# A change to a kernel

A Trainium2 kernel in raw Bass. Each change is traced through the code before it is run; then its result is given, and at the end why.

## The inputs

From the reference program:

~~~python
D_MODEL = 1024
BATCH = 1
SEQ = 256
DEPTH = 2
CTX_LEN = 256
GRID_W = 64
N_MOD = 9
D_FF = 2816
NORM_EPS = 1e-6
RWKV_HEAD = 64
D_RWKV = 3 * D_MODEL // 4
RWKV_HEADS = D_RWKV // RWKV_HEAD
DECAY_RANK = 64
ICLR_RANK = 64
GATE_RANK = 128
DECAY_SCALE = 0.606531
GN_EPS = 64e-5
D_FOURIER = D_MODEL // 4
FOURIER_GROUPS = 4
FOURIER_GROUP = D_FOURIER // FOURIER_GROUPS
D_A_IN = 3 * D_RWKV + DECAY_RANK + ICLR_RANK + GATE_RANK
D_EVEN_IN = D_A_IN + D_FOURIER
D_MIX_EVEN = D_RWKV + D_FOURIER
D_CONV = 3 * D_MODEL // 4
CONV_WIDTH = 31
POOL_WIDTHS = (2, 4, 8, 16)
D_POOL = D_MODEL // 4
POOL_GROUP = D_POOL // len(POOL_WIDTHS)
D_ODD_IN = 2 * D_CONV + D_POOL
D_MIX_ODD = D_CONV + D_POOL
HEAD_DIM = 64
ATTN_GROUPS = ((128, 1), (512, 4), (2048, 16))
N_GROUPS = len(ATTN_GROUPS)
HEADS_PER_GROUP = 6
N_ATTN_HEADS = N_GROUPS * HEADS_PER_GROUP
ATTN_WIDTH = N_ATTN_HEADS * HEAD_DIM
ATTN_OUT_WIDTH = HEADS_PER_GROUP * HEAD_DIM
NUM_BUCKETS = 32
MAX_DISTANCE = 2048
def setup_inputs(seed=0):
    out = dict(first_inputs(seed))
    for name, value in second_inputs(seed + 1).items():
        if name != "x":
            out[name + "_2"] = value
    return out
def setup_inputs(seed=0):
    import zlib
    import numpy as np
    out = dict(_drawn_inputs(seed))
    spreads = {}
    factors = {'ctx': 3.959,
     'c_ctx': 5.756,
     'e_k_k': 7.526,
     'e_gn_w': 7.342,
     'e_gn_b': 28.0,
     'o_conv_b': 8.0,
     'o_cnorm_g': 6.131,
     'o_pool_scale': 4.365,
     'rel_bias_2': 8.0,
     'b_in_2': 8.0}
    for name, (base, spread) in spreads.items():
        noise = np.random.default_rng([zlib.crc32(name.encode()), seed]).standard_normal(out[name].shape)
        drawn = base * np.exp(spread * noise) if base else spread * noise
        out[name] = __import__('jax').numpy.asarray(drawn.astype(out[name].dtype))
    for name, factor in factors.items():
        out[name] = (out[name] * factor).astype(out[name].dtype)
    return out
~~~

## The kernel

This version passes the check below. Parts that the changes do not touch are left out, as marked.

~~~python
from contextlib import ExitStack, contextmanager
import numpy as np
import concourse.bass as bass
from concourse import mybir
F32 = mybir.dt.float32
ALU = mybir.AluOpType
ACT = mybir.ActivationFunctionType
AX_X = mybir.AxisListType.X
P = 128
D = 1024
KD = D // P
SEQ = 256
DFF = 2816
KF = DFF // P
RW = 768
KR = RW // P
# ... lines 17 to 19 left out
CONVW = 31
POOLW = (2, 4, 8, 16)
LAT = SEQ // P
BOTH_TILES = range(6, 19)
HEADS = 6
GROUPS = ((128, 1), (512, 4), (2048, 16))
RET_H = 4
ALPHA = 4 ** 0.25
NEG = -1.0e30
# ... lines 29 to 35 stand in the diff
STREAM += [("e_in", 11, 1, "cols", "e_w_in", 0, 0), ("e_out", 4, 1, "cols", "e_w_out", 0, 0)]
STREAM += _ffn("f2_0", "ffn2_w_gu", DFF, "ffn2_w_down", 0) + _ffn("f1_1", "ffn1_w_gu", DFF, "ffn1_w_down", 1)
STREAM += [("o_in", 6, 1, "pair", "o_w_in", 0, RW), ("o_q", 1, 1, "cols", "o_w_in", 0, 2 * RW),
           ("o_out", 4, 1, "cols", "o_w_out", 0, 0)]
STREAM += _ffn("f2_1", "ffn2_w_gu", DFF, "ffn2_w_down", 1)
for _l in range(2):
    STREAM += [(f"qk_a{_l}", 9, 1, "cols", "w_in_2", _l, 0), (f"v_a{_l}", 5, 1, "cols", "w_in_2", _l, 2304),
               (f"qk_r{_l}", 8, 1, "cols", "w_in_2", _l, 3456), (f"v_r{_l}", 8, 1, "cols", "w_in_2", _l, 5504),
               (f"g_r{_l}", 8, 1, "cols", "w_in_2", _l, 7552), (f"gate{_l}", 8, 1, "cols", "w_in_2", _l, 9600),
# ... lines 45 to 52 stand in the diff
    table, slot, group = {}, 0, 0
    for name, slots, per_group, cut, matrix, layer, col in STREAM:
        st = Stage()
        st.slots, st.per_group, st.cut, st.matrix, st.layer, st.col = slots, per_group, cut, matrix, layer, col
        st.first, st.group = slot, group
        table[name] = st
        slot, group = slot + slots, group + slots // per_group
    return table
# ... lines 61 to 67 stand in the diff
    VEC[_name] = (_at, _n)
    _at += _n
NVEC = _at
class Steps:
    def __init__(self, known):
        self.known, self.found, self.count, self.open = known, {}, {}, {}
        self.sems = {}
    def step(self, name):
        engine = name.split(".")[0]
        assert name not in self.found, name
        self.count[engine] = self.count.get(engine, 0) + 1
        self.found[name] = [self.count[engine], 0]
        if engine in self.open:
            self.open[engine].append(name)
        return self.sems[engine], 1
    def past(self, name, i=0):
        if self.known is None:
            return self.sems[name.split(".")[0]], 1
        at, per = self.known[name]
        return self.sems[name.split(".")[0]], (at + per * i if per else at)
# ... lines 88 to 96 left out
        self.count[engine] = start + per * turns
# ... lines 98 to 102 left out
        self.pos = (st.first + j) % RING
        self.turn = (st.first + j) // RING + i
        g = j // st.per_group
        self.group = st.group + g + (RING // st.per_group) * i
        self.par = (st.group + g) % 2
        self.opens = j % st.per_group == 0
        self.closes = j % st.per_group == st.per_group - 1
        self.half = j % st.per_group
        self.item = g + (RING // st.per_group) * i
def program(nc, A, known):
    S = Steps(known)
    step, past = S.step, S.past
    with ExitStack() as ctx:
        def sb(name, *shape):
            return ctx.enter_context(nc.sbuf_tensor(name, [P, *shape], F32))
        def sem(name):
            return ctx.enter_context(nc.semaphore(name))
        ring = sb("ring", RING, SLOT)
        h = sb("h", 2, KD, SEQ)
        y = sb("y", 2, KD, SEQ)
        vec = sb("vec", NVEC)
# ... lines 124 to 130 stand in the diff
        rs = sb("rs", 2, SEQ)
        sg = sb("sg", 2, 2 * SEQ)
        arena_floats = 36500
        arena = sb("arena", arena_floats)
        ps = ctx.enter_context(nc.psum_tensor("ps", [P, 8, 512], F32))
        cursor = [0]
        def take(*shape):
            n = int(np.prod(shape))
            ap = arena[:, cursor[0]:cursor[0] + n]
            cursor[0] += n
            assert cursor[0] <= arena_floats, (cursor[0], shape)
            letters = "abcde"[:len(shape)]
            if len(shape) > 1:
                ap = ap.rearrange(f"p ({' '.join(letters)}) -> p {' '.join(letters)}",
                                  **dict(zip(letters[1:], shape[1:])))
            return ap
        def V(name, k=0, n=1):
            at = VEC[name][0]
            if isinstance(k, int):
                return vec[:, at + k:at + k + n]
# ... lines 151 to 160 stand in the diff
        two_in = sem("block_two_params_in")
        bias_out = sem("bias_out")
        strips_in = sem("strips_in")
        brow_in = sem("brow_in")
        out_done = sem("out_done")
        def slots(eng, engine, name, peel=False):
            st = ST[name]
            full, rest = divmod(st.slots, RING)
            begin = 0
            if peel or full == 1:
                for j in range(RING):
                    s = Slot(st, 0, j)
                    s.key = f"{name}_p{j}"
                    yield s
                begin = 1
            if full - begin > 0:
                with S.loop(eng, engine, full - begin) as i:
                    for j in range(RING):
                        s = Slot(st, i + begin, j)
                        s.i, s.key = i, f"{name}_{j}"
                        yield s
            for j in range(rest):
                s = Slot(st, full, j)
                s.i, s.key = 0, f"{name}_r{j}"
                yield s
        def slots_flat(name):
            st = ST[name]
            for j in range(st.slots):
# ... lines 189 to 196 stand in the diff
        z_a = take(20, 2 * SEQ)
        z_f = take(2, SEQ)
        omu, hmu, omka = take(20), take(20), take(6)
        masks_at = cursor[0]
        level_mask = take(2, 7, P)
        pair_mask = take(2, 2, P)
        scan_reset = take(4, P)
        masks = arena[:, masks_at:cursor[0]]
# ... lines 205 to 213 left out
        cursor[0] = big_at
# ... lines 215 to 240 left out
        cursor[0] = 0
# ... lines 242 to 247 left out
        pool_at = cursor[0]
        band = take(4, 2, SEQ)
        pool_w = take(4, P)
        pool_params = arena[:, pool_at:cursor[0]]
        CONV_PE = KR // 2
        cursor[0] = KF * 512
# ... lines 254 to 259 stand in the diff
        qk_r = take(16, SEQ)
        v_r = take(2, 2048)
        g_r = take(16, SEQ)
        gates = take(16, SEQ)
        brow = take(1280 + 2048)
        strip = take(18, SEQ)
        scratch_at = cursor[0]
# ... lines 267 to 269 left out
        cursor[0] = scratch_at
        rot_a, rot_b = take(2, SEQ), take(2, SEQ)
        cursor[0] = scratch_at
# ... lines 273 to 279 left out
        def seg2(bank, n=1):
            return ps[:, bank, :].rearrange("p (s t) -> p s t", s=2)
        dist_bias = pt_sb.rearrange("p a b -> p (a b)")[:, 0:512]
        strips = bass.AP(A["scratch"].tensor, 255, [[511, P], [P * 512, 18], [1, SEQ]])
        tile_done = sem("tile_done")
        LEVELS = 7
# ... lines 286 to 346 stand in the diff
            nc.gpsimd.memset(shift_pad, 0.0).then_inc(*step("pool.pad_zero"))
            pool.dma_start(ups, A["ups"][0]).then_inc(ups_in, 16)
            with S.loop(pool, "pool", KR) as t:
                pool.wait_ge(*past("pe.up4", t))
                pool.dma_start(ups, A["ups"][bass.ds(t + 1, 1)][0]).then_inc(ups_in, 16)
                for d in range(2):
# ... lines 353 to 370 left out
            pool.wait_ge(psum_free, released("f1_1_gu"))
            pool.dma_start(rope, A["rope"]).then_inc(two_in, 16)
            pool.dma_start(decay, A["decay"]).then_inc(two_in, 16)
            pool.dma_start(sc_sb[0:32, 0, 0:512], A["onehot"]).then_inc(two_in, 16)
            pool.dma_start(sc_sb[0:32, 0, 512:530], A["rel_bias"]).then_inc(two_in, 16)
            pool.dma_start(sc_sb[0:18, 1, 0:512], A["distmask"]).then_inc(two_in, 16)
            at = VEC["conv_w"][0] + (KR - CONV_PE) * CONVW
# ... lines 378 to 382 left out
            pool.wait_ge(psum_free, released("o_in"))
            pool.dma_start(pool_params, A["pool_params"]).then_inc(pool_in, 16)
            for l in range(2):
                if l:
                    pool.wait_ge(psum_free, released("g_r0"))
                pool.dma_start(brow, A["brow"][l:l + 1, :].to_broadcast([P, 3328])).then_inc(brow_in, 16)
        @block.tensor
        def _(pe):
            mm = nc.tensor.matmul
            def linear(name, x, n, kts=KD, tiles=2, rows=P):
                st = ST[name]
                for s in slots(pe, "pe", name):
                    pe.wait_ge(landed[s.pos], landed_by(name, s))
                    if s.opens:
                        pe.wait_ge(psum_free, s.group + 1)
# ... lines 398 to 406 stand in the diff
                            last = mm(out, w, rhs_, start=(k == 0 and s.opens), stop=(k == kts - 1 and s.closes))
                    last.then_inc(slots_used, 1)
            def linear_tok(name, x):
                for s in slots(pe, "pe", name):
                    pe.wait_ge(landed[s.pos], landed_by(name, s))
                    pe.wait_ge(psum_free, s.group + 1)
# ... lines 413 to 416 left out
                    last.then_inc(slots_used, 1)
# ... lines 418 to 423 left out
            def norm(name, segs):
                sum_tiles(f"{name}_sum", [y[:, 0:segs, k, :] for k in range(KD)],
                          seg2(4)[:, 0:segs], lambda k: f"act.{name}_sq{k // 4}" if k % 4 == 0 else None)
                pe.wait_ge(*past(f"act.{name}_y"))
            def ffn(name, x, n):
                linear(name + "_gu", x, n)
                pe.wait_ge(psum_free, released(name + "_down"))
                hx = (lambda k: hid[:, k]) if n == 512 else (lambda k: hid1[:, k, 0])
                linear(name + "_down", hx, n, kts=11, tiles=1)
# ... lines 433 to 442 stand in the diff
            for s in slots_flat("e_in"):
                pe.wait_ge(landed[s.pos], landed_by("e_in", s))
                pe.wait_ge(psum_free, s.group + 1)
                for m in range(2):
                    both = 2 * s.l + m in BOTH_TILES
                    for k in range(KD):
                        out = seg2(2 * s.par + m) if both else ps[:, 2 * s.par + m, 0:SEQ]
                        last = mm(out, ring[:, s.pos, (k * 2 + m) * P:(k * 2 + m + 1) * P],
                                  y2(k) if both else y1(k), start=(k == 0), stop=(k == KD - 1))
                last.then_inc(slots_used, 1)
            pe.wait_ge(psum_free, released("e_out"))
# ... lines 454 to 469 left out
            with S.loop(pe, "pe", KR) as t:
# ... lines 471 to 483 left out
                for d in range(2):
# ... lines 485 to 497 left out
                    for hd in range(2):
                        for q, src in enumerate((bz, kz)):
                            bank = 2 * q
                            if hd == 1:
                                pe.wait_ge(*past(f"dve.{'bk'[q]}mat{d}0", t))
                            for c in range(4):
                                at, own = (c % 2) * 256, slice(c * P, (c + 1) * P)
# ... lines 505 to 510 left out
                            last.then_inc(*step(f"pe.{'bk'[q]}mat{d}{hd}"))
# ... lines 512 to 536 left out
                    for j, c in enumerate(ORDER[d]):
# ... lines 538 to 543 left out
                        for hd in range(2):
                            half = slice(hd * 64, hd * 64 + 64)
# ... lines 546 to 552 left out
                        for hd in range(2 if j >= LAT else 0):
                            half = slice(hd * 64, hd * 64 + 64)
# ... lines 555 to 557 left out
                        for hd in range(2):
                            half = slice(hd * 64, hd * 64 + 64)
# ... lines 560 to 573 left out
                        for hd in range(2):
                            half = slice(hd * 64, hd * 64 + 64)
# ... lines 576 to 587 left out
                mm(ps[:, 2, 0:SEQ], blk[:], p_ex_f[:, 0:SEQ], start=True, stop=True).then_inc(*step("pe.gn_var"))
                pe.wait_ge(*past("dve.bonus", t))
                mm(ps[:, 3, 0:SEQ], blk[:], cum_f[:, 0:SEQ], start=True, stop=True).then_inc(*step("pe.coef"))
# ... lines 591 to 599 left out
            pe.wait_ge(psum_free, released("o_out"))
# ... lines 601 to 629 left out
            for l in range(2):
# ... lines 631 to 638 left out
                pe.wait_ge(psum_free, released(f"ap{l}"))
# ... lines 640 to 652 left out
                for n, (hd, qt) in enumerate(QT):
# ... lines 654 to 667 left out
                    for b in range(nb):
                        g, kt = b // (qt + 1), b % (qt + 1)
                        col = (g * HEADS + hd) * 64
# ... lines 671 to 673 left out
                for hd in range(RET_H):
# ... lines 675 to 686 left out
                    for vt in range(4):
                        for mt in range(2):
                            col = hd * 512 + vt * P
# ... lines 690 to 704 left out
                pe.wait_ge(psum_free, released(f"out{l}"))
# ... lines 706 to 711 left out
                pe.wait_ge(psum_free, released(f"fx_{l}_gu"))
                layer_norm(f"ln{l}0")
                ffn(f"fx_{l}", h1, SEQ)
                pe.wait_ge(psum_free, ST[f"fx_{l}_down"].group + 8 + 2)
                layer_norm(f"ln{l}1")
        @block.scalar
        def _(act):
            f = nc.scalar.activation
            def norm(name, before, segs, l, idx, final=False):
                act.wait_ge(psum_free, released(before))
                for q in range(2):
                    f(y[:, 0:segs, 4 * q:4 * q + 4, :], h[:, 0:segs, 4 * q:4 * q + 4, :], ACT.Square) \
                        .then_inc(*step(f"act.{name}_sq{q}"))
                act.wait_ge(*past(f"pe.{name}_sum"))
# ... lines 726 to 731 stand in the diff
                    else:
                        for sgm in range(segs):
                            last = f(y[:, sgm, k], y[:, sgm, k], ACT.Identity,
                                     bias=mod[:, l, 3 * idx, k, sgm:sgm + 1])
                last.then_inc(*step(f"act.{name}_y"))
            def gate_up(name, n):
# ... lines 738 to 749 stand in the diff
            f(z_a[0:64, 18], z_a[0:64, 18], ACT.Tanh)
            f(z_a[:, 19, 0:SEQ], z_a[:, 19, 0:SEQ], ACT.Sigmoid).then_inc(*step("act.mix_acts"))
            for c in range(LAT):
                act.wait_ge(*past(f"pe.four_c{c}"))
                f(four[:, c].rearrange("p a b -> p (a b)"), ps[:, 4 + c, :], ACT.Copy).then_inc(*step(f"act.four_c{c}"))
            act.wait_ge(*past("pe.four_t"))
            f(y[:, 0, 6:8, :].rearrange("p a b -> p (a b)"), ps[:, 0, :], ACT.Copy).then_inc(*step("act.four_out"))
            with S.loop(act, "act", KR) as t:
# ... lines 758 to 793 left out
                f(p_inv_f[:, 0:SEQ], ps[:, 2, 0:SEQ], ACT.Sqrt, bias=V("gneps"), scale=1.0 / 64).then_inc(*step("act.gn_std"))
# ... lines 795 to 799 left out
            for s in slots(act, "act", "o_in"):
                act.wait_ge(slots_used, s.n + 1)
                f(sig_b[:, s.par], ps[:, 2 * s.par + 1, 0:SEQ], ACT.Sigmoid).then_inc(*step(f"act.{s.key}"))
# ... lines 803 to 809 left out
            f(rs[:, 0], ps[:, 4, 0:SEQ], ACT.Sqrt, bias=V("eps6"), scale=1.0 / RW).then_inc(*step("act.cn_std"))
            act.wait_ge(*past("dve.cn_y"))
            f(y[:, 0, 0:KR, :], u_acc, ACT.Silu).then_inc(*step("act.cn_y"))
# ... lines 813 to 816 left out
            act.dma_start(A["scratch"], dist_bias[0:18].unsqueeze(1).to_broadcast([18, P, 512])).then_inc(bias_out, 16)
            act.wait_ge(bias_out, 16)
            act.dma_start(strip, strips).then_inc(strips_in, 16)
            for l in range(2):
                act.wait_ge(psum_free, released(f"gate{l}"))
                f(g_r, g_r, ACT.Silu).then_inc(*step(f"act.g_r{l}"))
                act.wait_ge(psum_free, released(f"ap{l}"))
                f(gates, gates, ACT.Sigmoid).then_inc(*step(f"act.gate{l}"))
                def soften(n):
                    qt = QT[n][1]
                    act.wait_ge(*past(f"dve.nm{l}_{n}"))
                    width = P * (qt + 1)
# ... lines 829 to 845 left out
                for hd in range(RET_H):
# ... lines 847 to 854 left out
                    f(o_rs, ps[:, 3, 0:SEQ], ACT.Sqrt, bias=V("eps5"), scale=1.0 / 512).then_inc(*step(f"act.ostd{l}_{hd}"))
                def layer_norm(name, which):
# ... lines 857 to 859 left out
                    f(rs[:, 0], ps[:, 5, 0:SEQ], ACT.Sqrt, bias=V("eps5"), scale=1.0 / D).then_inc(*step(f"act.{name}_std"))
# ... lines 861 to 864 left out
                    if (l, which) == (1, 1):
                        f(rs[:, 1, 0:1], V("eps5"), ACT.Copy).then_inc(*step(f"act.{name}_y"))
# ... lines 867 to 870 left out
        def _(v):
            tt, ts, stt = nc.vector.tensor_tensor, nc.vector.tensor_scalar, nc.vector.scalar_tensor_tensor
# ... lines 873 to 878 left out
            def norm(name, segs, gains):
                v.wait_ge(*past(f"act.{name}_std"))
                nc.vector.reciprocal(rs[:, 0:segs], rs[:, 0:segs]).then_inc(*step(f"dve.{name}_rstd"))
                v.wait_ge(*past(f"dve.{name}_rstd"))
                for k in range(KD):
                    for sgm in range(segs):
                        last = stt(y[:, sgm, k], h[:, sgm, k], gains(k, sgm), rs[:, sgm], ALU.mult, ALU.mult)
                    last.then_inc(*step(f"dve.{name}_y{k}"))
            def gate_up(name, n):
                hx = hid if n == 512 else hid1
                for s in slots(v, "dve", name + "_gu"):
                    v.wait_ge(*past(f"act.{s.key}", s.i))
                    out = hx[:, bass.ds(s.l, 1)].rearrange("p k s t -> p (k s t)")
                    tt(out, sg[:, s.par, 0:n], ps[:, 2 * s.par + 1, 0:n], ALU.mult).then_inc(psum_free, 1)
            def add_gated(name, segs, l, which, tiles):
                for s in slots(v, "dve", name):
                    if not s.closes:
                        continue
                    v.wait_ge(slots_used, s.n + 1)
                    for m in range(tiles):
                        k = tiles * s.item + m
                        for sgm in range(segs):
                            at = (3 * l + which) * 2 * KD
                            hv = h[:, sgm, bass.ds(k, 1), :].rearrange("p a b -> p (a b)")
                            last = stt(hv, ps[:, 2 * s.par + m, sgm * SEQ:(sgm + 1) * SEQ],
                                       gate_f[:, bass.ds(at + 2 * k + sgm, 1)], hv, ALU.mult, ALU.add)
# ... lines 905 to 933 stand in the diff
            ts(hmu, V("mu", 0, 20), 0.5, None, ALU.mult).then_inc(*step("dve.mus"))
            v.wait_ge(*past("dve.mus"))
            v.wait_ge(*past("pool.pad_zero"))
            for s in slots_flat("e_in"):
                v.wait_ge(slots_used, s.n + 1)
                tiles = (2 * s.l, 2 * s.l + 1)
                if tiles[0] >= 20:
                    nc.vector.tensor_copy(z_f, ps[:, 2 * s.par:2 * s.par + 2, 0:SEQ]).then_inc(psum_free, 1)
# ... lines 942 to 953 left out
                last.then_inc(psum_free, 1)
                v.wait_ge(psum_free, s.group + 3)
                for ms, n in cuts:
                    last = tt(t_[:, ms, 0:n], pad[:, ms, 0:n, 0:SEQ], pad[:, ms, 0:n, 2:SEQ + 2], ALU.add)
                last.then_inc(*step(f"dve.{s.key}_t"))
                v.wait_ge(*past(f"dve.{s.key}_t"))
                for m in range(2):
                    n = 2 if tiles[m] in BOTH_TILES else 1
                    ts(t_[:, m, 0:n], t_[:, m, 0:n], hmu[:, tiles[m]:tiles[m] + 1], None, ALU.mult) \
                        .then_inc(*step(f"dve.{s.key}_h{m}"))
                for m in range(2):
                    n = 2 if tiles[m] in BOTH_TILES else 1
                    v.wait_ge(*past(f"dve.{s.key}_h{m}"))
                    last = stt(z_a[:, tiles[m], 0:n * SEQ].rearrange("p (s t) -> p s t", s=n),
                               pad[:, m, 0:n, 1:SEQ + 1], omu[:, tiles[m]:tiles[m] + 1], t_[:, m, 0:n], ALU.mult, ALU.add)
                last.then_inc(*step(f"dve.{s.key}_z"))
            v.wait_ge(*past("dve.e_in_u9_z"))
            v.wait_ge(psum_free, released("e_out"))
# ... lines 972 to 975 left out
            with S.loop(v, "dve", KR) as t:
                r_, k_, v_ = (z_a[:, bass.ds(t + 6 * n, 1), :].rearrange("p a b -> p (a b)") for n in range(3))
                v.wait_ge(tile_done, t + 1)
                ts(kkr, k_, V("k_k", t), None, ALU.mult).then_inc(*step("dve.kkr"))
                nc.vector.tensor_copy(v_ch, v_).then_inc(*step("dve.v_in"))
                v.wait_ge(*past("pe.kk_sum", t))
                ts(kk, ps[:, 5, :], 1e-24, None, ALU.max).then_inc(*step("dve.kk_max"))
# ... lines 983 to 986 left out
                for d in range(2):
# ... lines 988 to 990 left out
                    nc.vector.tensor_tensor_scan(cum_f, scan_reset.rearrange("p a b -> p (a b)"), sig[:, d], 0.0,
                                                 ALU.mult, ALU.add).then_inc(*step(f"dve.cum{d}"))
# ... lines 993 to 1007 left out
                    else:
                        tt(kdsum, kdsum, kd[:, 0:SEQ], ALU.add).then_inc(*step("dve.kdsum"))
# ... lines 1010 to 1018 left out
                    for hd in range(2):
                        for q, dst in enumerate((bmat, kmat)):
                            v.wait_ge(*past(f"pe.{'bk'[q]}mat{d}{hd}", t))
# ... lines 1022 to 1025 left out
                            tt(dst[:, hd, LAT:4, 0, :],
                               ps[:, 2 * q + 1, :].rearrange("p (c x) -> p c x", c=2)[:, :, 0:P],
                               pair_mask[:, d, 0].unsqueeze(1).to_broadcast([P, 2, P]),
                               ALU.mult).then_inc(*step(f"dve.{'bk'[q]}mat{d}{hd}"))
# ... lines 1030 to 1046 left out
                    for j, c in enumerate(ORDER[d]):
                        v.wait_ge(*past(f"pe.u{d}_{j}", t))
                        ts(nu_sb, ps[:, 7, 0:P], -1.0, None, ALU.mult).then_inc(*step(f"dve.u{d}_{j}"))
# ... lines 1050 to 1061 left out
                stt(cum_f[:, L], r_[:, L], V("r_k", t), kdsum, ALU.mult, ALU.mult).then_inc(*step("dve.bonus"))
                v.wait_ge(*past("pe.gn_sum", t))
                v.wait_ge(*past("act.y_ch", t))
                stt(cum2_f[:, L], ps[:, 1, L], -1.0 / 64, p_in_f[:, L], ALU.mult, ALU.add).then_inc(*step("dve.gn_cen"))
# ... lines 1066 to 1141 left out
            for l in range(2):
# ... lines 1143 to 1152 left out
                for n in range(8):
                    pair = qk_r[:, 2 * n:2 * n + 2]
# ... lines 1155 to 1164 left out
                def score(n):
                    hd, qt = QT[n]
                    width = P * (qt + 1)
                    view = sc_sb[:, n % 2].rearrange("p (g t) -> p g t", g=3)[:, :, 0:width]
                    bank = 4 + 2 * (n % 2)
                    src = ps[:, bank:bank + 2, :].rearrange("p a (g t) -> p (a g) t", t=SEQ)[:, 0:3, 0:width]
# ... lines 1171 to 1174 left out
                    stt(view, src, 0.125, bias, ALU.mult, ALU.add).then_inc(*step(f"dve.s{l}_{n}"))
# ... lines 1176 to 1182 left out
                for n, (hd, qt) in enumerate(QT):
                    if n + 1 < len(QT):
                        score(n + 1)
                    width = P * (qt + 1)
# ... lines 1187 to 1190 left out
                    ts(view, view, a_rl[:, n % 2:n % 2 + 1], None, ALU.mult).then_inc(*step(f"dve.p{l}_{n}"))
                for hd in range(RET_H):
# ... lines 1193 to 1198 left out
                    stt(o_sb, ps[:, 7, 0:SEQ].unsqueeze(1).to_broadcast([P, 4, SEQ]), -1.0 / 512, o_sb,
                        ALU.mult, ALU.add).then_inc(*step(f"dve.ocen{l}_{hd}"))
# ... lines 1201 to 1203 left out
                    tt(o_sb, o_sb, o_rs.unsqueeze(1).to_broadcast([P, 4, SEQ]), ALU.mult).then_inc(*step(f"dve.on{l}_{hd}"))
# ... lines 1205 to 1208 left out
                v.wait_ge(*past(f"act.gate{l}"))
                for s in slots(v, "dve", f"ap{l}"):
                    v.wait_ge(slots_used, s.n + 1)
                    tt(y[:, 0, 2 * s.l:2 * s.l + 2], ps[:, 2 * s.par:2 * s.par + 2, 0:SEQ],
                       gates[:, 2 * s.l:2 * s.l + 2], ALU.mult).then_inc(psum_free, 1)
                v.wait_ge(psum_free, released(f"rp{l}"))
                for s in slots(v, "dve", f"rp{l}"):
                    v.wait_ge(slots_used, s.n + 1)
                    tmp = sg[:, s.par, 0:SEQ]
                    tt(tmp, gates[:, bass.ds(8 + s.l, 1)].rearrange("p a b -> p (a b)"), ps[:, 2 * s.par, 0:SEQ],
                       ALU.mult).then_inc(*step(f"dve.{s.key}"))
                    v.wait_ge(*past(f"dve.{s.key}", s.i))
                    yk = y[:, 0, bass.ds(s.l, 1)].rearrange("p a b -> p (a b)")
                    tt(yk, yk, tmp, ALU.add).then_inc(psum_free, 1)
                def add_scaled(name, tiles):
                    for s in slots(v, "dve", name):
                        if not s.closes:
                            continue
                        v.wait_ge(slots_used, s.n + 1)
                        hv = h[:, 0, bass.ds(tiles * s.item, tiles), :]
                        stt(hv, hv, ALPHA, ps[:, 2 * s.par:2 * s.par + tiles, 0:SEQ], ALU.mult, ALU.add) \
                            .then_inc(psum_free, 1)
                def layer_norm(name, which):
                    v.wait_ge(*past(f"pe.{name}_mean"))
                    stt(y[:, 0], ps[:, 4, 0:SEQ].unsqueeze(1).to_broadcast([P, KD, SEQ]), -1.0 / D, h[:, 0],
                        ALU.mult, ALU.add).then_inc(*step(f"dve.{name}_cen"))
# ... lines 1235 to 1241 left out
                v.wait_ge(psum_free, released(f"fx_{l}_gu"))
# ... lines 1243 to 1246 left out
                v.wait_ge(psum_free, ST[f"fx_{l}_down"].group + 8 + 2)
# ... lines 1248 to 1250 left out
def _trace(nc, shapes, known):
    A = {k: nc.dram_tensor(f"in_{k}", s, F32, kind="ExternalInput").ap() for k, s in shapes.items()}
    A["out"] = nc.dram_tensor("out_0", (P, KD, SEQ), F32, kind="ExternalOutput").ap()
    A["scratch"] = nc.dram_tensor("dist_scratch", (18, P, 512), F32, kind="Internal").ap()
    return {name: tuple(at) for name, at in program(nc, A, known).found.items()}
def _constants():
    f = np.float32
    out = {}
    blk = np.kron(np.eye(2), np.ones((64, 64)))
# ... lines 1260 to 1267 left out
    pair = np.stack([np.stack([s < t, s <= t]), np.stack([s > t, s >= t])]).astype(float)
# ... lines 1269 to 1276 left out
    half = P
# ... lines 1278 to 1300 left out
def _layout(x):
    f = np.float32
    tiles = lambda a: np.ascontiguousarray(np.asarray(a, f).reshape(-1, P).T)
    twice = lambda a: np.repeat(tiles(a), 2, 1)
    b_feat, b_rows = [], []
    for l in range(2):
        b = np.asarray(x["b_in_2"][l], f)
        at = np.cumsum([0, 1152, 1152, 1152, 1024, 1024, 2048, 2048, 1024, 1024])
# ... lines 1309 to 1320 stand in the diff
        put(name, tiles(x["e_" + name]))
    put("final_g", tiles(x["final_g"]))
    put("conv_w", np.asarray(x["o_conv_w"][0], f).T.reshape(KR, P, CONVW).transpose(1, 0, 2).reshape(P, -1))
    put("conv_b", tiles(x["o_conv_b"]))
    put("cnorm_g", tiles(x["o_cnorm_g"]))
    put("pool_scale", tiles(x["o_pool_scale"]))
    put("b_in", np.concatenate(b_feat, 1))
# ... lines 1328 to 1335 left out
    for t in range(KR):
        cols = slice(t * P, (t + 1) * P)
# ... lines 1338 to 1351 left out
def kernel(**inputs):
# ... lines 1353 to 1355 left out
    arrays = _layout(inputs)
    shapes = {k: v.shape for k, v in arrays.items()}
    known = None
    for _ in range(2):
# ... lines 1360 to 1364 left out
~~~

## The check

Each version is built for the chip and then run in the instruction-level simulator with its race detector on. The run must end, and the outputs must be finite and agree with the reference within bounds. A version can fail by a data race, a semaphore race, a deadlock, NaN or inf, wrong values, a read of memory that it has not written, or a refusal by the build. The simulator fills memory that was never written with NaN and refuses most reads of bytes that still belong to an earlier tile.

## Change 1, to the kernel above

~~~diff
--- before.py
+++ after.py
@@ -29,7 +29,13 @@
 RING = 4
 SLOT = 2048
 DOWN_SLOT = 11 * P
-STREAM = [(f"ada{_l}", 36, 1, "cols", "ada_w", _l, 0) for _l in range(2)]
+STREAM = []
+ADA_TILES = 72
+ADA_PAIRS = 2 * ADA_TILES // 2
+ADA_RING = 8
+ADA_FIRST = 8
+ADA_ORDER = tuple(range(KD, 2 * KD)) + tuple(range(KD)) + tuple(range(2 * KD, 2 * ADA_TILES))
+ADA_GU, ADA_DOWN = 3, 4
 def _ffn(name, gate_up, up, down, l):
     return [(name + "_gu", 22, 1, "pair", gate_up, l, up), (name + "_down", 16, 2, "down", down, l, 0)]
 STREAM += _ffn("f1_0", "ffn1_w_gu", DFF, "ffn1_w_down", 0)
@@ -45,8 +51,9 @@
                (f"ap{_l}", 4, 1, "flat", "w_attn_proj_2", _l, 0), (f"rp{_l}", 8, 1, "tall", "w_ret_proj_2", _l, 0),
                (f"out{_l}", 4, 1, "cols", "w_out_2", _l, 0)]
     STREAM += _ffn(f"fx_{_l}", "w_ffn_gate_2", "w_ffn_up_2", "w_ffn_down_2", _l)
-WEIGHTS = ("ada_w", "ffn1_w_gu", "ffn1_w_down", "ffn2_w_gu", "ffn2_w_down", "e_w_in", "e_w_out", "o_w_in", "o_w_out",
+WEIGHTS = ("ffn1_w_gu", "ffn1_w_down", "ffn2_w_gu", "ffn2_w_down", "e_w_in", "e_w_out", "o_w_in", "o_w_out",
            "w_in_2", "w_attn_proj_2", "w_ret_proj_2", "w_out_2", "w_ffn_gate_2", "w_ffn_up_2", "w_ffn_down_2")
+SLOT_USED = {"cols": SLOT, "pair": SLOT, "down": DOWN_SLOT, "tall": SLOT, "flat": 3 * 256}
 class Stage:
     pass
 def place_stages():
@@ -61,7 +68,7 @@
 ST = place_stages()
 VEC = {}
 _at = 0
-for _name, _n in [("cc", 16), ("ada_b", 2 * 144), ("norm_g", 2 * 48), ("final_g", KD), ("mu", 20), ("w0", 12),
+for _name, _n in [("ada_b", 2 * 144), ("norm_g", 2 * 48), ("final_g", KD), ("mu", 20), ("w0", 12),
                   ("a0", 12), ("k_k", 6), ("k_a", 6), ("r_k", 6), ("gn_w", 6), ("gn_b", 6), ("conv_w", 6 * CONVW),
                   ("conv_b", 6), ("cnorm_g", 6), ("pool_scale", 2), ("b_in", 2 * 66), ("ln", 2 * 4 * KD),
                   ("eps6", 1), ("eps5", 1), ("gneps", 1)]:
@@ -124,7 +131,6 @@
         mod = sb("mod", 2, NMOD, KD, 2)
         gain = sb("gain", 2, 3, KD, 2)
         gate = sb("gate", 2, 3, KD, 2)
-        csil = sb("csil", KD, 2)
         ones = sb("ones", P)
         blk = sb("blk", P)
         ident = sb("ident", P)
@@ -151,10 +157,12 @@
             return vec[:, bass.ds(k + at, n)]
         for e in ("pe", "dve", "act", "pool"):
             S.sems[e] = sem(f"{e}_step")
+        cond_in = sem("cond_in")
+        ada_landed = [sem(f"ada{k}_landed") for k in range(ADA_RING)]
         landed = [sem(f"slot{k}_landed") for k in range(RING)]
         slots_used = sem("slots_used")
         psum_free = sem("psum_free")
-        params_in = sem("params_in")
+        vec_in, x_in, mats_in = sem("vec_in"), sem("x_in"), sem("mats_in")
         even_in = sem("even_params_in")
         ups_in = sem("ups_in")
         pool_in = sem("pool_params_in")
@@ -189,8 +197,10 @@
                 s = Slot(st, 0, 0)
                 s.i, s.l, s.n, s.key = 0, j, st.first + j, f"{name}_u{j}"
                 s.pos, s.turn = (st.first + j) % RING, (st.first + j) // RING
-                s.group = s_group = st.group + j
-                s.par, s.item = s_group % 2, j
+                g = j // st.per_group
+                s.group, s.par, s.item = st.group + g, (st.group + g) % 2, g
+                s.opens, s.half = j % st.per_group == 0, j % st.per_group
+                s.closes = s.half == st.per_group - 1
                 yield s
         def released(name):
             return ST[name].group + 2
@@ -254,6 +264,10 @@
         taps = take(CONV_PE * CONVW, P)
         hid = arena[:, 0:KF * 512].rearrange("p (k s t) -> p k s t", k=KF, s=2)
         hid1 = arena[:, 0:KF * SEQ].rearrange("p (k s t) -> p k s t", k=KF, s=1)
+        cursor[0] = KF * 512
+        ada_ring = take(ADA_RING, 2, D)
+        cond = take(2, D)
+        ada_products = take(2, D)
         cursor[0] = 0
         qk_a = take(18, SEQ)
         v_a = take(2, 1280)
@@ -286,61 +300,33 @@
         ORDER = ((2, 3, 0, 1), (3, 2, 1, 0))
         QT = [(hd, qt) for hd in range(HEADS) for qt in range(2)]
         CONV_BANKS = (4, 1, 3)
-        ADA_TURNS = 2 * ST["ada0"].slots // RING
         def landed_by(name, s):
-            return 16 * (s.turn + 1) if name[:3] == "ada" else 32 * (s.turn + 1) - 16 * ADA_TURNS
-        def adaln_slots(eng, engine, odd):
-            for l in range(2):
-                w = A["ada_w"][l].rearrange("(k p) m -> p k m", p=P)
-                for s in slots(eng, engine, f"ada{l}", peel=(l == 0)):
-                    if s.pos % 2 != odd:
-                        continue
-                    if not (isinstance(s.n, int) and s.n < RING):
-                        eng.wait_ge(slots_used, s.n - (RING - 1))
-                    eng.dma_start(ring[:, s.pos].rearrange("p (k m) -> p k m", k=KD),
-                                  w[:, :, bass.ds(256 * s.l, 256)]).then_inc(landed[s.pos], 16)
+            return 16 * (s.turn + 1)
+        def ada_sum_of(n):
+            return n + min(n + 1, 5 * KD)
         block = ctx.enter_context(nc.Block())
         @block.sync
         def _(sp):
-            adaln_slots(sp, "sp", 0)
-            for name, *_rest in STREAM[2:]:
-                st = ST[name]
-                w = A[st.matrix][st.layer].rearrange("(k p) m -> p k m", p=P)
-                for s in slots(sp, "sp", name):
-                    sp.wait_ge(slots_used, s.n - (RING - 1))
-                    slot = ring[:, s.pos]
-                    for q in range(2):
-                        if st.cut == "cols":
-                            dst = slot[:, q * 1024:(q + 1) * 1024].rearrange("p (k m) -> p k m", k=4)
-                            src = w[:, 4 * q:4 * q + 4]
-                            if name[:3] == "v_a" and s.key.endswith("r0"):
-                                dst = slot.rearrange("p (k h m) -> p k h m", k=KD, h=2)[:, :, q]
-                                src = w[:, :, st.col + 1024:st.col + 1152]
-                            else:
-                                src = src[:, :, bass.ds(st.col + 256 * s.l, 256)]
-                        elif st.cut == "pair":
-                            dst = slot.rearrange("p (k h m) -> p k h m", k=KD, h=2)[:, :, q]
-                            src, col = w, q * st.col if isinstance(st.col, int) else 0
-                            if q and not isinstance(st.col, int):
-                                src = A[st.col][st.layer].rearrange("(k p) m -> p k m", p=P)
-                            src = src[:, :, bass.ds(col + P * s.l, P)]
-                        else:
-                            k0, k1, at, width = {"down": ((0, 6), (6, 11)), "tall": ((0, 8), (8, 16)),
-                                                 "flat": ((0, 2), (2, 3))}[st.cut][q] + \
-                                {"down": (11 * s.half, P), "tall": (0, P), "flat": (0, 256)}[st.cut]
-                            dst = slot[:, k0 * width:k1 * width].rearrange("p (k m) -> p k m", m=width)
-                            src = w[:, at + k0:at + k1, bass.ds(width * s.item, width)]
-                        sp.dma_start(dst, src).then_inc(landed[s.pos], 16)
+            sp.dma_start(h[:], A["x"]).then_inc(x_in, 16)
+            for name, *_rest in STREAM:
+                used = SLOT_USED[ST[name].cut]
+                for s in slots(sp, "sp", name, peel=(name == "f1_0_gu")):
+                    if not (isinstance(s.n, int) and s.n < RING):
+                        sp.wait_ge(slots_used, s.n - (RING - 1))
+                    sp.dma_start(ring[:, s.pos, 0:used],
+                                 A[f"w_{name}"][bass.ds(s.l, 1)].rearrange("a p c -> p (a c)")).then_inc(landed[s.pos], 16)
             sp.wait_ge(*past("act.final"))
             sp.dma_start(A["out"], h[:, 0]).then_inc(out_done, 16)
             sp.wait_ge(out_done, 16)
         @block.gpsimd
         def _(pool):
-            pool.dma_start(vec[:], A["vec"]).then_inc(params_in, 16)
-            pool.dma_start(ones[:], A["mats"][0]).then_inc(params_in, 16)
-            pool.dma_start(blk[:], A["mats"][1]).then_inc(params_in, 16)
-            pool.dma_start(ident[:], A["mats"][2]).then_inc(params_in, 16)
-            pool.dma_start(h[:], A["x"]).then_inc(params_in, 16)
+            pool.dma_start(cond.rearrange("p a b -> p (a b)"), A["cond"].to_broadcast([P, 2 * D])).then_inc(cond_in, 16)
+            pool.dma_start(vec[:], A["vec"]).then_inc(vec_in, 16)
+            for n in range(ADA_RING):
+                pool.dma_start(ada_ring[:, n], A["ada_t"][n]).then_inc(ada_landed[n], 16)
+            for n in range(ADA_RING, ADA_PAIRS):
+                pool.wait_ge(*past(f"dve.ada_sum{ada_sum_of(2 * (n - ADA_RING) + 1)}"))
+                pool.dma_start(ada_ring[:, n % ADA_RING], A["ada_t"][n]).then_inc(ada_landed[n % ADA_RING], 16)
             pool.wait_ge(psum_free, released("e_in"))
             pool.dma_start(masks, A["masks"]).then_inc(even_in, 16)
             pool.dma_start(dft, A["dft"]).then_inc(even_in, 16)
@@ -398,9 +384,7 @@
                     for m in range(tiles):
                         for k in range(kts):
                             w = ring[:, s.pos, (k * tiles + m) * P:(k * tiles + m + 1) * P]
-                            if n == 2:
-                                out, rhs_ = ps[:, 2 * s.par + m, 0:2], x(k)
-                            elif n == SEQ:
+                            if n == SEQ:
                                 out, rhs_ = ps[:, 2 * s.par + m, 0:SEQ], x(k + kts * s.half)
                             else:
                                 out, rhs_ = seg2(2 * s.par + m), x(k + kts * s.half)
@@ -433,10 +417,7 @@
             y2 = lambda k: y[:, :, k, :]
             y1 = lambda k: y[:, 0, k, :]
             h1 = lambda k: h[:, 0, k, :]
-            pe.wait_ge(params_in, 80)
-            pe.wait_ge(*past("act.csil"))
-            linear("ada0", lambda k: csil[:, k, :], 2)
-            linear("ada1", lambda k: csil[:, k, :], 2)
+            pe.wait_ge(mats_in, 48)
             norm("n0", 2)
             ffn("f1_0", y2, 512)
             norm("n1", 2)
@@ -726,6 +707,8 @@
                 f(rs[:, 0:segs], seg2(4)[:, 0:segs], ACT.Sqrt, bias=V("eps6"), scale=1.0 / D) \
                     .then_inc(*step(f"act.{name}_std"))
                 for k in range(KD):
+                    if name == "n0":
+                        act.wait_ge(*past(f"dve.ada_sum{ada_sum_of(ADA_FIRST + k)}"))
                     act.wait_ge(*past(f"dve.{name}_y{k}"))
                     if final:
                         last = f(h[:, 0, k], y[:, 0, k], ACT.Copy)
@@ -738,12 +721,16 @@
                 for s in slots(act, "act", name + "_gu"):
                     act.wait_ge(slots_used, s.n + 1)
                     f(sg[:, s.par, 0:n], ps[:, 2 * s.par, 0:n], ACT.Silu).then_inc(*step(f"act.{s.key}"))
-            act.wait_ge(params_in, 80)
-            f(csil[:].rearrange("p a b -> p (a b)"), V("cc", 0, 16), ACT.Silu).then_inc(*step("act.csil"))
-            adaln_slots(act, "act", 1)
-            act.wait_ge(*past("dve.gates"))
+            for n, mat in enumerate((ones, blk, ident)):
+                act.dma_start(mat[:], A["mats"][n]).then_inc(mats_in, 16)
+            act.wait_ge(cond_in, 16)
+            f(cond, cond, ACT.Silu).then_inc(*step("act.cond"))
+            act.wait_ge(vec_in, 16)
+            act.wait_ge(x_in, 16)
             norm("n0", "f1_0_gu", 2, 0, 0)
-            gate_up("f1_0", 512)
+            for s in slots_flat("f1_0_gu"):
+                act.wait_ge(slots_used, s.n + 1)
+                f(sg[:, s.par], ps[:, 2 * s.par, :], ACT.Silu).then_inc(*step(f"act.{s.key}"))
             norm("n1", "e_in", 2, 0, 1)
             act.wait_ge(psum_free, released("e_out"))
             act.wait_ge(*past("dve.z_done"))
@@ -905,29 +892,66 @@
                     last.then_inc(psum_free, 1)
             gate_f = gate[:].rearrange("p a b c d -> p (a b c d)")
             mod_f = mod[:].rearrange("p a b c d -> p (a b c d)")
-            v.wait_ge(params_in, 80)
+            v.wait_ge(vec_in, 16)
             nc.vector.memset(rs[:], 0.0).then_inc(psum_free, 2)
+            nc.vector.memset(mod[:], 0.0).then_inc(*step("dve.mod_zero"))
+            v.wait_ge(*past("dve.mod_zero"))
+            v.wait_ge(*past("act.cond"))
+            ada_at, ada_sums = [0], [0]
+            def adaln(count):
+                for n in range(ada_at[0], min(ada_at[0] + count, 2 * ADA_TILES)):
+                    l, col = divmod(ADA_ORDER[n], ADA_TILES)
+                    if n % 2 == 0:
+                        v.wait_ge(ada_landed[n // 2 % ADA_RING], 16 * (n // 2 // ADA_RING + 1))
+                    for sgm in range(2 if l == 0 and col < 5 * KD else 1):
+                        m = ada_sums[0]
+                        if m >= 2:
+                            v.wait_ge(*past(f"dve.ada_sum{m - 2}"))
+                        nc.vector.tensor_tensor_reduce(
+                            ada_products[:, m % 2], ada_ring[:, n // 2 % ADA_RING, n % 2], cond[:, sgm], 1.0,
+                            V("ada_b", 144 * l + 2 * col + sgm), ALU.mult, ALU.add,
+                            mod[:, l, col // KD, col % KD, sgm:sgm + 1]).then_inc(*step(f"dve.ada_sum{m}"))
+                        ada_sums[0] = m + 1
+                    assert m == ada_sum_of(n)
+                    ada_at[0] = n + 1
+            def gain_of(l, c):
+                v.wait_ge(*past(f"dve.ada_sum{ada_sum_of(ADA_TILES * l + KD * (3 * c + 2) - 1)}"))
+                stt(gain[:, l, c].rearrange("p k s -> p (k s)"), mod[:, l, 3 * c + 1].rearrange("p k s -> p (k s)"), 1.0,
+                    V("norm_g", 48 * l + 16 * c, 16), ALU.add, ALU.mult).then_inc(*step(f"dve.gain{l}_{c}"))
+            def gate_of(l, c):
+                v.wait_ge(*past(f"dve.ada_sum{ada_sum_of(ADA_TILES * l + KD * (3 * c + 3) - 1)}"))
+                ts(gate[:, l, c].rearrange("p k s -> p (k s)"), mod[:, l, 3 * c + 2].rearrange("p k s -> p (k s)"),
+                   1.0 if c == 1 else 0.5, None, ALU.mult).then_inc(*step(f"dve.gate{l}_{c}"))
+            adaln(ADA_FIRST)
+            gain_of(0, 0)
+            v.wait_ge(*past("dve.gain0_0"))
+            gains = lambda l, idx: (lambda k, sgm: gain[:, l, idx, k, sgm:sgm + 1])
+            v.wait_ge(x_in, 16)
+            norm("n0", 2, gains(0, 0))
+            adaln(KD)
+            for s in slots_flat("f1_0_gu"):
+                v.wait_ge(*past(f"act.{s.key}"))
+                tt(hid[:, s.l].rearrange("p s t -> p (s t)"), sg[:, s.par], ps[:, 2 * s.par + 1, :], ALU.mult) \
+                    .then_inc(psum_free, 1)
+                adaln(ADA_GU)
+            gate_of(0, 0)
+            v.wait_ge(*past("dve.gate0_0"))
+            for s in slots_flat("f1_0_down"):
+                if s.closes:
+                    v.wait_ge(slots_used, s.n + 1)
+                    for sgm in range(2):
+                        hv = h[:, sgm, s.item, :]
+                        last = stt(hv, ps[:, 2 * s.par, sgm * SEQ:(sgm + 1) * SEQ], gate[:, 0, 0, s.item, sgm:sgm + 1], hv,
+                                   ALU.mult, ALU.add)
+                    last.then_inc(psum_free, 1)
+                adaln(ADA_DOWN)
+            adaln(2 * ADA_TILES)
             for l in range(2):
-                for s in slots(v, "dve", f"ada{l}"):
-                    v.wait_ge(slots_used, s.n + 1)
-                    tt(mod_f[:, bass.ds(144 * l + 4 * s.l, 4)].rearrange("p (a b) -> p a b", a=2),
-                       ps[:, 2 * s.par:2 * s.par + 2, 0:2],
-                       V("ada_b", 144 * l + 4 * s.l, 4).rearrange("p (a b) -> p a b", a=2), ALU.add) \
-                        .then_inc(psum_free, 1)
-            v.wait_ge(psum_free, released("f1_0_gu"))
-            for l in range(2):
-                by = mod[:, l].rearrange("p (c m) k s -> p c m (k s)", m=3)
-                stt(gain[:, l].rearrange("p c k s -> p c (k s)"), by[:, :, 1], 1.0,
-                    V("norm_g", 48 * l, 48).rearrange("p (c k) -> p c k", c=3), ALU.add, ALU.mult)
-                ts(gate[:, l, 0].rearrange("p k s -> p (k s)"), by[:, 0, 2], 0.5, None, ALU.mult)
-                ts(gate[:, l, 1].rearrange("p k s -> p (k s)"), by[:, 1, 2], 1.0, None, ALU.mult)
-                last = ts(gate[:, l, 2].rearrange("p k s -> p (k s)"), by[:, 2, 2], 0.5, None, ALU.mult)
-            last.then_inc(*step("dve.gates"))
-            v.wait_ge(*past("dve.gates"))
-            gains = lambda l, idx: (lambda k, sgm: gain[:, l, idx, k, sgm:sgm + 1])
-            norm("n0", 2, gains(0, 0))
-            gate_up("f1_0", 512)
-            add_gated("f1_0_down", 2, 0, 0, 1)
+                for c in range(3):
+                    if (l, c) != (0, 0):
+                        gain_of(l, c)
+                        gate_of(l, c)
+            v.wait_ge(*past("dve.gate1_2"))
             norm("n1", 2, gains(0, 1))
             ts(omu, V("mu", 0, 20), -1.0, 1.0, ALU.mult, ALU.add)
             ts(omka, V("k_a", 0, 6), -1.0, 1.0, ALU.mult, ALU.add)
@@ -1309,12 +1333,33 @@
         b_feat.append(tiles(np.concatenate([b[at[0]:at[2]], b[at[3]:at[5]], b[at[6]:at[9]]])))
         b_rows.append(np.concatenate([b[at[2]:at[3]], np.zeros(P, f), b[at[5]:at[6]]]))
     con = _constants()
-    arrays = {name: x[name] for name in WEIGHTS}
+    arrays = {}
+    cols = np.asarray(x["ada_w"], f).transpose(0, 2, 1).reshape(2 * ADA_TILES, P, D)[list(ADA_ORDER)]
+    arrays["ada_t"] = cols.reshape(ADA_PAIRS, 2, P, D).transpose(0, 2, 1, 3)
+    arrays["cond"] = np.concatenate([np.asarray(x["c"][0], f), np.asarray(x["c_ctx"], f)])[None]
+    for name, n_slots, per_group, cut, matrix, layer, col in STREAM:
+        w = np.asarray(x[matrix][layer], f)
+        w = w.reshape(-1, P, w.shape[1])
+        if cut == "cols" and name[:3] == "v_a":
+            w = np.concatenate([w[:, :, col:col + 1152], np.zeros((KD, P, P), f)], 2)
+            laid = w.reshape(KD, P, n_slots, 256).transpose(2, 1, 0, 3)
+        elif cut == "cols":
+            laid = w[:, :, col:col + 256 * n_slots].reshape(KD, P, n_slots, 256).transpose(2, 1, 0, 3)
+        elif cut == "pair":
+            other = w[:, :, col:] if isinstance(col, int) else np.asarray(x[col][layer], f).reshape(KD, P, -1)
+            two = np.stack([a[:, :, 0:P * n_slots].reshape(KD, P, n_slots, P) for a in (w, other)])
+            laid = two.transpose(3, 2, 1, 0, 4)
+        elif cut == "down":
+            laid = w.reshape(2, 11, P, KD, P).transpose(3, 0, 2, 1, 4)
+        elif cut == "tall":
+            laid = w.reshape(16, P, KD, P).transpose(2, 1, 0, 3)
+        else:
+            laid = w.reshape(3, P, n_slots, 256).transpose(2, 1, 0, 3)
+        arrays[f"w_{name}"] = laid.reshape(n_slots, P, SLOT_USED[cut])
     vec = np.zeros((P, NVEC), f)
     def put(name, a):
         at, n = VEC[name]
         vec[:, at:at + n] = a
-    put("cc", np.stack([tiles(x["c"][0]), tiles(x["c_ctx"])], 2).reshape(P, -1))
     put("ada_b", np.concatenate([twice(x["ada_b"][l]) for l in range(2)], 1))
     put("norm_g", np.concatenate([twice(x["norm_g"][l]) for l in range(2)], 1))
     for name in ("k_k", "k_a", "r_k", "gn_w", "gn_b", "mu", "w0", "a0"):
~~~

### Trace

1. Hunks in order.
   - STREAM loses the two `ada` stages; ADA constants are added.
   - WEIGHTS drops `ada_w`; SLOT_USED gives the floats used per slot cut.
   - VEC drops `cc` and the `csil` buffer goes.
   - Semaphores: `params_in` is replaced by `vec_in`, `x_in`, `mats_in`; `cond_in` and eight `ada_landed` are new.
   - `slots_flat` now computes groups through `per_group`.
   - The arena gains `ada_ring`, `cond`, `ada_products` from offset KF*512.
   - `landed_by` becomes 16 per turn; `ada_sum_of` maps an ordered column to its last sum.
   - SP loads `h`, then one DMA per ring slot. Pool loads `cond`, `vec` and the ada pairs.
   - PE drops the ada matmuls and waits `mats_in` 48.
   - ACT loads the matrices, takes Silu of `cond`, waits on ada sums in n0, and uses a flat f1_0 gate.
   - DVE computes the modulation with `tensor_tensor_reduce`, interleaved with f1_0.
   - `_layout` builds the pre-tiled arrays.

2. Stage numbering. f1_0_gu is now first: slots 0..21, groups 0..21. f1_0_down is slots 22..37, groups 22..29. e_in has group 30. `nc.vector.memset(rs[:], 0.0).then_inc(psum_free, 2)` gives the initial two; 22 gate/up releases and 8 down releases reach 32, which is `released("e_in")`. In `slots_flat`, down slot j has g = j // 2, so j = 0, 1 give group 22 and j = 14, 15 give group 29. e_in with per_group 1 keeps its earlier values.

3. Ring loads. For f1_0_gu with peel, j = 0..3 are integers below RING and skip the wait; slot 4 waits `slots_used` >= 1, slot 21 waits 18. Each load gives one increment of 16, and `landed_by` asks 16*(turn+1): slot 0 asks 16, slot 4 asks 32, slot 21 (turn 5) asks 96. A reload of a position waits until its former slot is used, so two loads of one position do not overlap. The counts agree.

4. New arena space. `ada_ring` occupies 11264..27648, `cond` ..29696, `ada_products` ..31744, below 36500. `hid` ends at 11264, so no overlap with it. `cond` is written by DMA, then ACT after `cond_in` 16, then read by DVE after `past("act.cond")`. `vec` is behind `vec_in` on DVE and ACT; `h` is behind `x_in` on both.

5. Ada pair supply. Pairs 0..7 are loaded at once; pair 8 waits for the sum of column position 1, `ada_sum_of(1)` = 1+2 = 3, and pair 71 waits for position 127, 127+40 = 167. DVE asks 16 for pair 0 and 16*(71//8+1) = 144 for pair 71. Nine loads per ring position make 144, so supply closes.

6. The order of columns. `ADA_ORDER` starts with 8..15, then 0..7, then 16 upward. So positions 0..7 hold scale columns 8..15 of layer 0, and positions 8..15 hold shift columns 0..7. All have `col < 5 * KD`, so each gives two sums. `adaln(ADA_FIRST)` runs n = 0..7: sums m = 0, 1 for n = 0, m = 6, 7 for n = 3, m = 14, 15 for n = 7. The assert holds, since `ada_sum_of(7)` = 7+8 = 15. Within it, the wait on `ada_sum{m-2}` always names an earlier sum.

7. What does the next DVE instruction wait for? `gain_of(0, 0)` starts with `v.wait_ge(*past(f"dve.ada_sum{ada_sum_of(ADA_TILES * l + KD * (3 * c + 2) - 1)}"))`. With l = 0, c = 0 the argument is 8*2-1 = 15, and `ada_sum_of(15)` = 15 + min(16, 40) = 31. The argument is a column number, but `ada_sum_of` is indexed by position; under the rotated order column 15 sits at position 7, whose sum is 15. Sum 31 is column 7, at position 15.

8. Is sum 31 produced before that wait? Only `adaln(KD)` produces m = 16..31, and it is written after `gain_of(0, 0)`, after `v.wait_ge(*past("dve.gain0_0"))`, and after `norm("n0", 2, gains(0, 0))`, all on the vector engine.

9. Semaphore values. DVE steps are: `mod_zero` = 1, sums 0..15 = 2..17, `gain0_0` = 18, `n0_rstd` = 19, `n0_y0..7` = 20..27, sums 16..31 = 28..43. `step` counts per engine from zero, and `past` returns the recorded count in the second trace. The wait is therefore DVE semaphore >= 43. At that point at most 17 increments can have happened.

10. Could another engine lift that semaphore? `step` returns `self.sems[engine]` by the name's prefix, and the `dve.` steps are attached to vector instructions. Could the queue pass the wait? The Trainium skill says VectorE's queue is strict FIFO, so instructions behind the stuck one do not overtake. The stream stops at 17.

11. Consequence elsewhere. ACT writes the n0 squares, waits for `pe.n0_sum`, does `n0_std`, then waits for `ada_sum_of(8)` = 17 as its first n0 shift, which needs DVE step 19 or above in the new order (28). PE waits for `act.n0_y`. SP has filled four slots and waits for `slots_used`. Pool waits for sum 3 and 5 and so on, and stops once it needs a sum above 15. No engine releases DVE.

12. Remaining places. The tail: 8+8+66 = 82 columns after gate/up, plus 15*4 = 142 before the last down release, so positions 142, 143 (ring slot 7, 25600..27648) run after `psum_free` reaches 32. Pool's `masks` lie at 10798..13614, the end of `hid` and ring slots 0 and 1, consumed by then. The places of `dft`, `shift_pad` and `ups` are left out, so nothing is concluded about those against slot 7.

13. Other gain calls, such as (0,1): column 39 at position 39, and later ones, have position equal to column because the rotation covers only 0..15. `gate_of(0, 0)` asks position 23, done by then. The fault is confined to the (0,0) gain. The layout sums `c . ada_w` over D per column, matching the reduce.

14. Weighing. The self-wait in `gain_of(0, 0)` is met before any n0 output and on every schedule, ahead of the possible overlap in step 12, which is never reached. The operands of `tensor_tensor_reduce`, with a per-partition initial value, fit what the Trainium skill allows for pointer scalars. The forecast is that the vector engine stops at count 17 waiting for 43, and the run ends in deadlock.

Verdict before the run: it deadlocks (chance of passing: 3 in 100).

### Result

The version deadlocked.

~~~text
DeadlockException: Deadlock detected!
simulate(): machine quiescent with 6 timeline(s) still parked — deadlock:
  Core 0: DVE waits for an instruction of its own.
  The program has branches, so an instruction said to be still to come may never run.
  Core 0: DVE is stuck at I-7694 (TensorScalarPtr, kernel.py:919): dve_step (Sem101) is 17 and must be >= 43. DVE I-7694 (TensorScalarPtr, kernel.py:919) would add 1, but DVE is stuck at it; 638 more instructions would add to it.
  Core 0: ACT is stuck at I-6728 (EventSemaphore, just before kernel.py:717): dve_step (Sem101) is 17 and must be >= 29. DVE I-7694 (TensorScalarPtr, kernel.py:919) would add 1, but DVE is stuck at it; 638 more instructions would add to it.
  Core 0: SP is stuck at I-11819 (FusedRegOps, just before kernel.py:316): slots_used (Sem117) is 0 and must be >= 1. PE I-1736 (Matmult, kernel.py:391) would add 1, but comes 19 instructions after I-1707, where PE is stuck; 161 more instructions would add to it.
  Core 0: PL is stuck at I-1372 (DMACopy, kernel.py:329): dve_step (Sem101) is 17 and must be >= 31. DVE I-7694 (TensorScalarPtr, kernel.py:919) would add 1, but DVE is stuck at it; 638 more instructions would add to it.
  Core 0: PE is stuck at I-1707 (RegisterMove, just after kernel.py:406): act_step (Sem102) is 4 and must be >= 5. ACT I-6758 (Activation, kernel.py:717) would add 1, but comes 23 instructions after I-6728, where ACT is stuck; 246 more instructions would add to it.
~~~

## Trying a fix

Steps 7 to 9 found it: DVE, parked at 17 and needing 43, asks in `gain_of(0, 0)` for sum 31, because column 15 is passed to `ada_sum_of` as a position. The repair can translate columns through `ADA_ORDER`; `gate_of` has the same slip, harmless at its columns.

~~~diff
--- before.py
+++ after.py
@@ -916,9 +916,9 @@
                     ada_at[0] = n + 1
             def gain_of(l, c):
-                v.wait_ge(*past(f"dve.ada_sum{ada_sum_of(ADA_TILES * l + KD * (3 * c + 2) - 1)}"))
+                v.wait_ge(*past(f"dve.ada_sum{ada_sum_of(ADA_ORDER.index(ADA_TILES * l + KD * (3 * c + 2) - 1))}"))
                 stt(gain[:, l, c].rearrange("p k s -> p (k s)"), mod[:, l, 3 * c + 1].rearrange("p k s -> p (k s)"), 1.0,
                     V("norm_g", 48 * l + 16 * c, 16), ALU.add, ALU.mult).then_inc(*step(f"dve.gain{l}_{c}"))
             def gate_of(l, c):
-                v.wait_ge(*past(f"dve.ada_sum{ada_sum_of(ADA_TILES * l + KD * (3 * c + 3) - 1)}"))
+                v.wait_ge(*past(f"dve.ada_sum{ada_sum_of(ADA_ORDER.index(ADA_TILES * l + KD * (3 * c + 3) - 1))}"))
                 ts(gate[:, l, c].rearrange("p k s -> p (k s)"), mod[:, l, 3 * c + 2].rearrange("p k s -> p (k s)"),
                    1.0 if c == 1 else 0.5, None, ALU.mult).then_inc(*step(f"dve.gate{l}_{c}"))
~~~

Column 15 maps to position 7 and sum 15, DVE step 17, which is already reached, so the vector engine goes on to n0 and the later sums. Every other column asked for keeps its number. No buffer or count changes. The risk is a fault hidden until now: positions 142 and 143 are read after the release that lets Pool load the even parameters, whose places are partly left out. A pass is more likely than not. Chance of passing: 77 in 100.

The patched version passed the check.

The run confirms that with the sum 15 wait the run ends and the outputs agree with the reference; the patched version was not run on a chip. It cures the fault and gives up no overlap and no part of the change. The `gate_of` hunk was not tested alone, and it yields the same sums as before. The pass does not show where the left-out `dft`, `shift_pad` and `ups` lie against ring slot 7.

## Why change 1 failed

The rule is that a wait cannot be met by increments queued behind it on its own engine. The code's order and the message show it. The Trainium skill names unsatisfiable semaphore waits as a cause of hangs, so a chip would hang too (not run).

Before the change, `v.wait_ge(psum_free, released("f1_0_gu"))` stood behind both `ada` loops, whose releases it counted, so nothing that it needed came later on DVE.

The trace in hindsight. The forecast was right, and steps 7 to 9 decided it.

Step 11 is false in two counts. "needs DVE step 19 or above in the new order (28)": sum 17 is step 29, as ACT's line prints. "Pool waits for sum 3 and 5 and so on": pair 9 waits for place 3, whose sum is 7. Pool parks at step 31, which is sum 19, the wait for pair 12.

Step 12 leaves open the overlap with `dft`, `shift_pad` and `ups`, whose places are left out. The patched version keeps those lines and met no error in the simulator with its race detector on; it was not run on a chip.

To carry over. When a change reorders work and a wait is computed from an index, check whether the index is a logical column or a place in the new order, and, where the awaited step is on the waiting engine itself, that it is issued before the wait.
